# A change to a kernel

A Trainium2 kernel in raw Bass. Each change is traced through the code before it is run; then its result is given, and at the end why.

## The inputs

From the reference program:

~~~python
D_MODEL = 2048
BATCH = 1
SEQ = 256
DEPTH = 1
N_HEADS = 16
HEAD_DIM = 128
ATTN_WIDTH = N_HEADS * HEAD_DIM
MOBA_BLOCK = 256
MOBA_TOPK = 3
Q_CHUNK = 64
CONV_WIDTH = 1024
CONV_KERNEL = 31
D_FF = 5632
LN_EPS = 1e-5
DN_ALPHA = (2 * DEPTH) ** 0.25
DN_BETA = (8 * DEPTH) ** -0.25
IN_SPLITS = [ATTN_WIDTH, ATTN_WIDTH, ATTN_WIDTH, 2 * CONV_WIDTH, D_MODEL, D_MODEL]
IN_COLS = sum(IN_SPLITS)
kernel_name = "moba_conformer_gated_hybrid_deepnorm"
_drawn_inputs = setup_inputs
def setup_inputs(seed: int = 0) -> dict:
    key = jax.random.key(seed)
    ks = jax.random.split(key, 24)
    f32 = jnp.float32
    nrm = lambda k, shape, s: jax.random.normal(k, shape, f32) * s
    gain = lambda k, n: 1.0 + nrm(k, (DEPTH, n), 0.02)
    bias = lambda k, n: nrm(k, (DEPTH, n), 0.02)
    return {
        "x": jax.random.normal(ks[0], (BATCH, SEQ, D_MODEL), f32),
        "ln1_g": gain(ks[1], D_MODEL), "ln1_b": bias(ks[2], D_MODEL),
        "ffn1_wg": nrm(ks[3], (DEPTH, D_MODEL, D_FF), D_MODEL ** -0.5),
        "ffn1_wu": nrm(ks[4], (DEPTH, D_MODEL, D_FF), D_MODEL ** -0.5),
        "ffn1_wd": nrm(ks[5], (DEPTH, D_FF, D_MODEL), DN_BETA * D_FF ** -0.5),
        "w_in": nrm(ks[6], (DEPTH, D_MODEL, IN_COLS), D_MODEL ** -0.5),
        "conv_dw": nrm(ks[7], (DEPTH, CONV_KERNEL, 1, CONV_WIDTH), CONV_KERNEL ** -0.5),
        "conv_db": bias(ks[8], CONV_WIDTH),
        "conv_ln_g": gain(ks[9], CONV_WIDTH), "conv_ln_b": bias(ks[10], CONV_WIDTH),
        "w_conv_out": nrm(ks[11], (DEPTH, CONV_WIDTH, D_MODEL), DN_BETA * CONV_WIDTH ** -0.5),
        "w_attn_out": nrm(ks[12], (DEPTH, ATTN_WIDTH, D_MODEL), DN_BETA * ATTN_WIDTH ** -0.5),
        "w_out": nrm(ks[13], (DEPTH, D_MODEL, D_MODEL), DN_BETA * D_MODEL ** -0.5),
        "ln2_g": gain(ks[14], D_MODEL), "ln2_b": bias(ks[15], D_MODEL),
        "ffn2_wg": nrm(ks[16], (DEPTH, D_MODEL, D_FF), D_MODEL ** -0.5),
        "ffn2_wu": nrm(ks[17], (DEPTH, D_MODEL, D_FF), D_MODEL ** -0.5),
        "ffn2_wd": nrm(ks[18], (DEPTH, D_FF, D_MODEL), DN_BETA * D_FF ** -0.5),
        "ln3_g": gain(ks[19], D_MODEL), "ln3_b": bias(ks[20], D_MODEL),
    }
def setup_inputs(seed=0):
    import zlib
    import numpy as np
    out = dict(_drawn_inputs(seed))
    spreads = {}
    factors = {'ln1_g': 2.681,
     'ln1_b': 2.69,
     'conv_db': 8.0,
     'conv_ln_g': 160.699,
     'conv_ln_b': 168.867,
     'ln2_g': 2.757,
     'ln2_b': 2.718,
     'ln3_g': 24.644,
     'ln3_b': 24.365}
    for name, (base, spread) in spreads.items():
        noise = np.random.default_rng([zlib.crc32(name.encode()), seed]).standard_normal(out[name].shape)
        drawn = base * np.exp(spread * noise) if base else spread * noise
        out[name] = __import__('jax').numpy.asarray(drawn.astype(out[name].dtype))
    for name, factor in factors.items():
        out[name] = (out[name] * factor).astype(out[name].dtype)
    return out
~~~

## The kernel

This version passes the check below. Parts that the changes do not touch are left out, as marked.

~~~python
from contextlib import ExitStack
import numpy as np
import concourse.bass as bass
from concourse import mybir
F32 = mybir.dt.float32
F32R = mybir.dt.float32r
ACT = mybir.ActivationFunctionType
ALU = mybir.AluOpType
AX_X = mybir.AxisListType.X
P = 128
D = 2048
T = 256
TT = T // P
# ... lines 14 to 22 left out
COLS = 512
UK = 2
# ... lines 25 to 29 left out
KD = D // P
# ... lines 31 to 34 left out
UC = KC // UK
NFF = FF // COLS
ND = D // COLS
BLK = COLS // P
# ... lines 39 to 41 left out
SC = 3 * P
STEP = 32
QD = P // STEP
GK = 4
GW = GK * COLS
SLOTS = 6
MIX_SLOTS = 8
ALL_SLOTS = 11
RING = 4
PIECES = KD // GK
PLAIN = 8
A11, A21, A12, A22, S1, S2, S3, S4 = range(8)
BX, BY, BZ, BW = range(4)
PARTS = ((0, 0, 1), (0, 1, 2), (1, 0, 1), (1, 1, 2), (0, 2, 4), (1, 2, 4), (2, 0, 2), (2, 2, 4), (3, 0, 2), (3, 2, 4))
PARTED = 4
WARM = 10
FULL = ("P1a", "P1b", "D1", "D2", "P5a", "P5b", "P6a", "P3a", "P6b", "P3b", "P7a", "P7b", "D3", "P4a", "P2a", "P2b",
        "D4", "P4b")
FIRST = ("P1", "P5", "P2", "u1", "P6", "u3", "P7", "P3", "g1", "D3", "P4", "g3", "D4")
HALF_SOURCE = {"P1": "qa", "P5": "qa", "P6": "qa", "P4": "qa", "P7": "ra", "P3": "ua", "P2": "ga", "u1": "rb", "u3": "ub",
               "g1": "qb", "g3": "gb"}
FULL_LOADS = {"qa": "P4a", "qb": "P4b", "ra": "P7a", "D1": "D1", "ua": "P3a", "D2": "D2", "rb": "P7b", "ub": "P3b",
              "D3": "D3", "gb": "P2b", "ga": "P2a", "D4": "D4"}
FIRST_LOADS = {"qa": "P4", "ra": "P7", "ua": "P3", "ga": "u3", "rb": "u1", "ub": "u3", "qb": "g1", "D3": "D3", "gb": "g3",
               "D4": "D4"}
MIXING = ("P1a", "P1b", "Q1", "Q2", "P5a", "P5b", "P6a", "P3a", "P6b", "P3b", "P7a", "P7b", "Q3", "P4a", "P2a", "P2b",
# ... lines 68 to 81 stand in the diff
CONV_CHUNKS = (U_COL + CC, U_COL, U_COL + CC + COLS, U_COL + COLS)
BLOCK_CHUNKS = tuple((Q_COL + g * COLS, K_COL + g * COLS, V_COL + g * COLS) for g in range(NG)) + (
    (GA_COL + 2 * COLS, GA_COL, GA_COL + COLS), (GA_COL + 3 * COLS, GC_COL, GC_COL + COLS))
BLOCKS = len(BLOCK_CHUNKS)
GATE_CHUNKS = (GC_COL + 2 * COLS, GC_COL + 3 * COLS)
# ... lines 87 to 101 left out
class Groups:
    def __init__(self):
        self.at, self.first, self.load_at, self.row_no, self.sum_no, self.tail = {}, {}, {}, {}, {}, []
        self.block_no, self.full_no = {}, {}
        self.order, self.freed, self.begin, self.rows_end = [], [], {}, []
        n = rows = sums = 0
        for f in range(2):
            if f:
                n, sums = self.mixing(n, sums)
                n, sums = self.output(n, sums)
# ... lines 112 to 149 left out
    def mixing(self, n, sums):
# ... lines 151 to 157 left out
        for g, (q_col, k_col, v_col) in enumerate(BLOCK_CHUNKS):
# ... lines 159 to 161 left out
            for name, last in MIXING_LOADS.items():
                self.load_at["mix", g, name] = len(self.order)
                matrix, p = WEIGHTS.get(name, ("q", int(name[1]) - 1 if name[0] == "Q" else 0))
                self.load("mix", {"g": k_col, "u": v_col, "q": q_col}[matrix], p, self.at["mix", g, last])
            for name in MIXING_SUMS if g <= NG else MIXING_SUMS[:1] + MIXING_SUMS[2:]:
                sums += 1
                self.sum_no["mix", g, "T1b" if g and name == "T3a" else name] = sums
            n += len(MIXING)
        self.first["gates"] = n
        self.begin["gates"] = (n, len(self.order))
        for c, col in enumerate(GATE_CHUNKS):
            for p in range(PIECES):
                self.load_at["gates", PIECES * c + p] = len(self.order)
                self.load("mix", col, p, n)
                n += 1
# ... lines 177 to 200 stand in the diff
    def slots(self):
# ... lines 202 to 215 stand in the diff
            if mix - 2 <= k < mix:
                allowed = (4, 5)
            elif mix + 4 <= k < gates:
                allowed = (0, 1, 2, 3, 4, 6, 7)
            elif gates <= k < outs:
                allowed = (0, 1, 4)
            else:
                allowed = tuple(free)
            x = min(allowed, key=lambda y: free[y])
            where.append(x)
            wait.append(free[x] if free[x] >= 0 else None)
            if mix <= k < outs and x in new:
# ... lines 228 to 236 stand in the diff
            free[x] = self.freed[k]
        return where, wait, count
class Segment:
    def __init__(self, before, n, chunks, iters):
        self.n, self.chunks, self.iters = n, chunks, iters
# ... lines 242 to 253 left out
    def split(self, j):
        return (self.split0 + j) % SPLIT
# ... lines 256 to 275 left out
def build(nc, stream, groups, xT, x, ln, conv_ln, conv_w, conv_b, consts, out):
    attn_out, conv_out = segments()
    UNITS = conv_out.unit(0, ND * UC)
    G = Groups()
    slot_of, slot_wait, slot_count = G.slots()
# ... lines 281 to 288 left out
    with ctx:
# ... lines 290 to 308 left out
        at = [x_at]
# ... lines 310 to 313 left out
        xF_hi = ffn("xF_hi", [P, 8, 2 * GK, P], F32R)
        raw_F_at = at[0]
        xF_lo = ffn("xF_lo", [P, 8, 2 * GK, P], F32R)
        raw_F = place("raw_F", [P, 8, 2 * GK, P], at=raw_F_at)
# ... lines 318 to 321 left out
        g_raw = [place(f"g_raw{x}", [P, GK, COLS], at=raw_at + 4 * GW * x) for x in range(2)]
# ... lines 323 to 350 left out
        at = [c_at - 4 * GW]
        def mix(name, shape, dt=F32):
# ... lines 353 to 361 left out
        at = [res_at]
# ... lines 363 to 382 left out
        acc = ctx.enter_context(nc.psum_tensor("acc", [P, 4, COLS], F32))
        tb = ctx.enter_context(nc.psum_tensor("tb", [P, 4, COLS], F32))
        def sem(name):
            return ctx.enter_context(nc.semaphore(name))
# ... lines 387 to 389 left out
        unit_used = sem("unit_used")
# ... lines 391 to 394 left out
        lhs_lo = sem("lhs_lo")
        x_loaded = [sem(f"x_loaded{q}") for q in range(4)]
        g_loaded = [sem(f"g_loaded{x}") for x in range(ALL_SLOTS)]
        zeros_ready = sem("zeros_ready")
        part_loaded = [sem(f"part_loaded{q}") for q in range(len(PARTS))]
        part_hi = sem("part_hi")
        part_lo = sem("part_lo")
        g_hi_ready = sem("g_hi_ready")
# ... lines 403 to 408 stand in the diff
        t3a_ready = sem("t3a_ready")
        t4a_ready = sem("t4a_ready")
        t4b_ready = sem("t4b_ready")
        kept_out = sem("kept_out")
# ... lines 413 to 420 left out
        x_hi = sem("x_hi")
        x_lo = sem("x_lo")
        s_raw = sem("s_raw")
        s_made = sem("s_made")
# ... lines 425 to 468 left out
        out_rows = sem("out_rows")
# ... lines 470 to 475 left out
        b_ln1 = 0
        b_heads = b_ln1 + 8
        b_convt = b_heads + NG
        b_merge = b_convt + 4
        b_ln2 = b_merge + 2 * ND
# ... lines 481 to 488 left out
        def lo_count(n):
            return n + 1 - PARTED
        def wait_lo(engine, n):
            if n < PARTED:
                engine.wait_ge(part_lo, max(h for h, part in enumerate(PARTS) if part[0] == n) + 1)
            else:
                engine.wait_ge(g_lo_ready, lo_count(n))
# ... lines 496 to 503 left out
        def factors(f):
            return {0: 0, "mix": 1, "out": 2, 1: 3}[f]
# ... lines 506 to 525 left out
        def piece(p, t):
# ... lines 527 to 529 left out
        def out_piece(p, t):
            blocks, rows = slice(GK * p, GK * (p + 1)), slice(t * P, (t + 1) * P)
            return oT_hi[:, blocks, rows], oT_lo[:, blocks, rows]
        def merged_bank(c, t):
            return 2 * t + c % 2
        def source(f, b, name):
            return g_raw[slot_of[G.load_at[f, b, name]]]
# ... lines 537 to 551 left out
        def f32(ap):
            return ap.bitcast(F32)
        block = ctx.enter_context(nc.Block())
        @block.sync
        def _(sp):
            def load(seg, i, j):
                v = seg.before(i, j, RAW)
                if v is not None:
                    sp.wait_ge(lo_ready, v)
                src = stream[bass.ds(seg.unit(i, j), 1)].rearrange("a p n -> p (a n)")
                sp.dma_start(raw[:, seg.raw(j)], src).then_inc(raw_loaded[seg.raw(j)], 16)
# ... lines 563 to 577 left out
            def load_part(h):
                k, first, last = PARTS[h]
# ... lines 580 to 624 left out
            sp.wait_ge(o_stored, 16 * NG)
            for g in range(NG):
                sp.dma_start(oT[:, HG * g:HG * (g + 1)], heads_out[g]).then_inc(o_loaded, 16)
# ... lines 628 to 632 left out
            sp.wait_ge(g_used, NO)
            for k in range(2):
                sp.dma_start(cgb[:, k], conv_ln[k:k + 1].to_broadcast([P, CC])).then_inc(cgb_loaded, 16)
# ... lines 636 to 638 left out
            sp.wait_ge(conv_step, 2 + KC * TAPS)
            sp.wait_ge(acc_out[1], 2 * (u1_attn + 3))
            sp.dma_start(res[:, 0], kept[:, 0]).then_inc(res_loaded, 16)
            load_once(conv_out)
            sp.dma_start(res[:, 1], kept[:, 1]).then_inc(res_loaded, 16)
            slot_free(KO, 4)
            load_group(KO)
            sp.wait_ge(tr_full, t_convt + 4)
            load_group(KO + 1)
            load_group(KO + 2)
            sp.wait_ge(lo_ready, UNITS - 2)
# ... lines 650 to 657 stand in the diff
            for k in range(K1, K2):
                if k in G.behind_out:
                    sp.wait_ge(g_used, N1)
                load_group(k)
# ... lines 662 to 664 left out
            pieces = [(0, slice(p * COLS, (p + 1) * COLS)) for p in range(ND)] + [(1, cols) for cols in LAST_COLS]
            for n, (t, cols) in enumerate(pieces):
                sp.wait_ge(ln_ready, 18 + n + 1)
                sp.dma_start(out[t * P:(t + 1) * P, cols], res[:, t, cols]).then_inc(stored, 16)
            sp.wait_ge(stored, 16 * len(pieces))
        @block.scalar
        def _(act):
            def hi(seg, i, *units):
                for j in units:
                    v = seg.before(i, j, SPLIT)
                    if v is not None:
                        act.wait_ge(unit_used, v)
                    elif j % 2 == 0:
                        act.wait_ge(g_used, max(n for n in range(NO) if n % RING == seg.split(j) // 2) + 1)
                    act.wait_ge(raw_loaded[seg.raw(j)], seg.loaded(i, j))
                    act.activation(w_hi[:, seg.split(j)], raw[:, seg.raw(j)], ACT.Copy).then_inc(hi_ready, 1)
# ... lines 681 to 732 left out
            def factors_hi(f):
                for n, s_n in enumerate((S1, S3, S2, S4)):
                    act.wait_ge(s_made, 4 * factors(f) + n + 1)
                    act.activation(xF_hi[:, s_n], raw_F[:, s_n], ACT.Copy).then_inc(x_hi, 1)
# ... lines 737 to 741 left out
            def split_plain(n, k):
                loaded(k)
                g_split(n, g_raw[slot_of[k]])
            def split(f, b, name, load):
                g_split(G.at[f, b, name], source(f, b, load))
            def split_loaded(f, b, name, load):
                loaded(G.load_at[f, b, load])
                split(f, b, name, load)
            def split_sum(f, b, name, load, total):
                act.wait_ge(t_ready, G.sum_no[f, b, total])
                split(f, b, name, load)
# ... lines 753 to 781 left out
            def first_block(f):
                b = 1
                X, Y, Z, W = (tb[:, bank] for bank in (BX, BY, BZ, BW))
# ... lines 785 to 810 left out
            def full_block(f, b):
                X, Y, Z, W = (bank_sets[b % 2][:, bank] for bank in (BX, BY, BZ, BW))
# ... lines 813 to 1090 left out
            for t in range(TT):
                for half in range(2):
                    block_hi(cT_hi[:, BLK * half:BLK * (half + 1), t * P:(t + 1) * P], 2 * t + half,
                             t_convt + 2 * t + half + 1)
            hi(attn_out, 3, 6, 7)
            def merged_hi(c):
                for t in range(TT):
                    if c < 2:
                        act.wait_ge(tr_full, t_merge + 2 * c + t + 1)
                        act.activation(raw_F[:, (A11, A21)[t], BLK * c:BLK * (c + 1)],
                                       tb[:, merged_bank(c, t)].rearrange("p (b n) -> p b n", b=BLK),
# ... lines 1102 to 1151 stand in the diff
                    loaded(k2 + g)
                    g_split(n2 + g, g_raw[slot_of[k2 + g]])
            after_norm(t_ln2, b_ln2, up_ahead)
            ffn(1)
        @block.vector
        def _(dve):
            steps = [0]
            pieces_done = [0]
            def lo(seg, i, *units):
                for j in units:
                    dve.wait_ge(hi_ready, seg.unit(i, j) + 1)
                    s = seg.split(j)
                    dve.tensor_tensor(w_lo[:, s], raw[:, seg.raw(j)], f32(w_hi[:, s]),
                                      ALU.subtract).then_inc(lo_ready, 1)
            def tile_full(seg, i, c, last, t):
                if t == 0:
                    dve.wait_ge(tile0_full, seg.chunk(i, c) + 1)
                else:
                    dve.wait_ge(unit_used, seg.unit(i, last) + 1)
            def block_lo(dst, hi_part, bank, done):
                dve.wait_ge(lhs_hi, done)
                dve.tensor_tensor(dst, tb[:, bank].rearrange("p (b n) -> p b n", b=BLK), f32(hi_part),
                                  ALU.subtract).then_inc(lhs_lo, 1)
# ... lines 1175 to 1178 left out
            def g_lo_of(n, source):
                dve.wait_ge(g_hi_ready, lo_count(n))
                dve.tensor_tensor(g_lo[:, n % RING], source[:], f32(g_hi[:, n % RING]),
                                  ALU.subtract).then_inc(g_lo_ready, 1)
            def loaded(k):
                dve.wait_ge(g_loaded[slot_of[k]], 16 * (slot_count[k] - sum(slot_of[h] == slot_of[k] for h in range(PARTED))))
            def add(out, a, b):
                dve.tensor_tensor(out[:], a[:], b[:], ALU.add).then_inc(t_ready, 1)
            def lo_group(f, b, name, load):
                g_lo_of(G.at[f, b, name], source(f, b, load))
            def split_done(f, b, name):
                dve.wait_ge(g_lo_ready, lo_count(G.at[f, b, name]))
            def load_done(f, b, name):
                loaded(G.load_at[f, b, name])
# ... lines 1193 to 1221 left out
            def half_sums_before(f, b):
                qa, ra, ua = (source(f, b, name) for name in ("qa", "ra", "ua"))
# ... lines 1224 to 1264 left out
            def full_block(f, b):
                qa, qb, ra, ua, ub, gb = (source(f, b, name) for name in ("qa", "qb", "ra", "ua", "ub", "gb"))
# ... lines 1267 to 1308 left out
            def hidden_lo_last(f):
                for t in range(TT):
                    dve.wait_ge(h_hi, TT * ups(f, NFF - 1) + t + 1)
                    dve.tensor_tensor(last_hidden(hT_lo, t), last_turn(t), f32(last_hidden(hT_hi, t)),
                                      ALU.subtract).then_inc(h_lo, 1)
# ... lines 1314 to 1325 left out
            def stats_last(f, t, c):
                if t == 0:
                    dve.wait_ge(rows_full, ND * f + c + 1)
                else:
                    dve.wait_ge(g_used, G.tail[f] + 2 + c + 1)
                return dve.bn_stats(stats[:, t, c], tail_bank(c, t))
            def factor_sum(f, n):
                m = 4 * factors(f)
                if f == 0:
                    x11, x21 = (x_stage[:, 0:2 * GK, t * P:(t + 1) * P] for t in range(TT))
# ... lines 1336 to 1350 stand in the diff
                dve.tensor_tensor(xF_lo[:, s_n], raw_F[:, s_n], f32(xF_hi[:, s_n]), ALU.subtract).then_inc(x_lo, 1)
            def plain_block_rest(f):
                for g in range(5, 8):
                    g_lo_of(G.first[f, 0] + g, g_raw[slot_of[G.load_at[f, 0, g]]])
                    for m in {5: range(4), 6: (0, 1), 7: (2, 3)}.get(g, ()):
                        if g == 5:
                            factor_sum(f, m)
# ... lines 1358 to 1366 left out
            def finish_stats(t, last, groups):
                dve.wait_ge(ln_step, step(last))
                done = step(dve.bn_aggr(mv[:, t], stats[:, t, 0:groups].rearrange("p a b -> p (a b)")))
                dve.wait_ge(ln_step, done)
                dve.tensor_scalar(var_eps[:, t], mv[:, t, 1:2], EPS, None, ALU.add).then_inc(var_ready, 1)
# ... lines 1372 to 1392 left out
            def norm(n, b0, ahead, last_rows, dst):
                gb = ln_gb[n]
                def piece_lo(m):
                    t, p = NORM_ORDER[m]
                    hi_part, lo_part = dst(p, t)
# ... lines 1398 to 1420 left out
                ahead(4)
                piece_lo(7)
                rs[0] += 2
            def plain_rows(m, t):
# ... lines 1425 to 1431 stand in the diff
            def plain_stats(m, t):
                c = OUT_PLAIN[m]
                dve.wait_ge(acc_out[1], 2 * (u1_end + m) + t + 1)
                return dve.bn_stats(stats[:, t, c], res[:, t, c * COLS:(c + 1) * COLS])
# ... lines 1436 to 1438 left out
            u_cols, g_cols = (slice(c * COLS, (c + 1) * COLS) for c in (OUT_U, OUT_G))
            def u_rows(t):
                bank, n, behind = ((BZ, 2, "P3b"), (BW, 3, "P5b"))[t]
                dve.wait_ge(forked, forks("out", 0, n))
                dve.scalar_tensor_tensor(out=res[:, t, u_cols], in0=res[:, t, u_cols], scalar=ALPHA, in1=act_sb[:, t],
                                         op0=ALU.mult, op1=ALU.subtract).then_inc(u_scaled, 1)
                dve.wait_ge(g_used, G.at["out", 0, behind] + 1)
                dve.wait_ge(u_scaled, t + 1)
                dve.tensor_tensor(res[:, t, u_cols], res[:, t, u_cols], acc[:, bank], ALU.add).then_inc(out_rows, 1)
            def g_rows(t):
                dve.wait_ge(g_used, G.at["out", 0, ("P2b", "P4b")[t]] + 1)
                dve.scalar_tensor_tensor(out=res[:, t, g_cols], in0=res[:, t, g_cols], scalar=ALPHA, in1=acc[:, (BY, BX)[t]],
                                         op0=ALU.mult, op1=ALU.add).then_inc(out_rows, 1)
            def pair_stats(n, t, c):
                dve.wait_ge(out_rows, n)
                dve.bn_stats(stats[:, t, c], res[:, t, c * COLS:(c + 1) * COLS])
            rs = [0]
            def part_low(h):
                k, first, last = PARTS[h]
# ... lines 1458 to 1490 left out
            def norm_first(gb):
                def piece_lo(m):
                    t, p = NORM_ORDER[m]
                    hi_part, lo_part = piece(p, t)
                    block_lo(lo_part, hi_part, 2 * t + p % 2, b_ln1 + m + 1)
                last = [stats_last(0, 0, c) for c in range(ND)][-1]
# ... lines 1497 to 1756 left out
            def merge(c):
                for t in range(TT):
                    tile_full(conv_out, 0, c, UC * (c + 1) - 1, t)
                    dve.tensor_tensor(sig_c[:, c, t], sig_c[:, c, t], acc[:, t], ALU.mult).then_inc(acc_out[0], 1)
                for t in range(TT):
                    dve.wait_ge(acc_out[0], 2 * (u0_convo + c) + t + 1)
                    dve.tensor_tensor(sig_a[:, c, t], sig_a[:, c, t], sig_c[:, c, t], ALU.add).then_inc(merged, 1)
            def merged_lo(c):
                for t in range(TT):
                    blocks, rows = slice(BLK * c, BLK * (c + 1)), slice(t * P, (t + 1) * P)
                    block_lo(oT_lo[:, blocks, rows], oT_hi[:, blocks, rows], merged_bank(c, t),
                              b_merge + 2 * c + t + 1)
            lo(conv_out, 0, 0, 1, 2, 3)
            attn_rows(ND)
            lo(conv_out, 0, 4, 5, 6, 7)
            merge(0)
# ... lines 1773 to 1840 stand in the diff
                    g_lo_of(n2 + g, g_raw[slot_of[k2 + g]])
            norm(1, b_ln2, up_ahead, mix_last_rows, piece)
            ffn(1)
            gb = ln_gb[2]
            finish_stats(0, [stats_last(1, 0, c) for c in range(ND)][-1], ND)
# ... lines 1846 to 1866 left out
        def _(pool):
# ... lines 1868 to 1880 left out
            def add_from_hbm(f, b, onto, name, ready):
                k = G.load_at[f, b, name]
                pool.dma_start(out=source(f, b, onto)[:].rearrange("p k n -> p (k n)"), in_=groups[k],
                               accum_op=ALU.add).then_inc(ready, 16)
# ... lines 1885 to 1918 left out
            def mixing_sums(g):
# ... lines 1920 to 1929 left out
                if g:
                    pool.wait_ge(t_ready, G.sum_no[f, g, "T1a"])
                    add_from_hbm(f, g, "ra", "ua", t3a_ready)
                if heads:
                    pool.wait_ge(t_ready, G.sum_no[f, g, "T1b"])
                k = G.load_at[f, g, "rb"]
                pool.wait_ge(g_loaded[slot_of[k]], 16 * (slot_count[k] - sum(slot_of[h] == slot_of[k] for h in range(PARTED))))
                add_from_hbm(f, g, "rb", "ub", t3b_ready)
                pool.wait_ge(g_lo_ready, lo_count(G.at[f, g, "P6a"]))
                add_from_hbm(f, g, "qa", "ga", t4a_ready)
                pool.wait_ge(g_lo_ready, lo_count(G.at[f, g, "P6b"]))
                add_from_hbm(f, g, "qb", "gb", t4b_ready)
            pool.wait_ge(t_ready, G.sum_no[0, 1, "T1"])
# ... lines 1943 to 1948 left out
                mixing_sums(g)
                if 0 < g <= NG:
                    store_heads(g - 1)
            for n in range(2, 4):
# ... lines 1953 to 1965 stand in the diff
                add_from_hbm(f, g, "qb", "gb", t4b_ready)
            out_sums()
            for n in range(4, 6):
                power(n)
# ... lines 1970 to 1973 left out
        def _(pe):
# ... lines 1975 to 1982 left out
            def chunk(seg, i, j0, n, pair, x, use, groups=None, after={}, ready={}):
                for units in groups or groups_of(n):
                    for t in range(TT):
# ... lines 1986 to 1990 left out
                        for j in units:
# ... lines 1992 to 1995 left out
                            for b in range(UK):
                                mm = product(acc[:, 2 * pair + t], x, UK * j + b, rows, seg.split(j0 + j), b,
# ... lines 1998 to 2004 left out
            def turn(bank, blocks):
                for n, b in enumerate(blocks):
                    mm = pe.transpose(tb[:, bank, n * P:(n + 1) * P], b, ident[:])
# ... lines 2008 to 2012 left out
            def wait_lhs(n):
                return lambda: pe.wait_ge(lhs_lo, n)
            def mm3(bank, x_hi_ap, x_lo_ap, n, blk, begin, end):
                pe.matmul(bank, x_hi_ap, g_hi[:, n % RING, blk], start=begin, stop=False, skip_group_check=True)
                pe.matmul(bank, x_hi_ap, g_lo[:, n % RING, blk], start=False, stop=False, skip_group_check=True)
                return pe.matmul(bank, x_lo_ap, g_hi[:, n % RING, blk], start=False, stop=end, skip_group_check=True)
            def product_group(f, b, name, bank, factor, half=0, begin=False):
                n = G.at[f, b, name]
                wait_lo(pe, n)
                for blk in range(GK):
                    mm = mm3(bank, xF_hi[:, factor, GK * half + blk], xF_lo[:, factor, GK * half + blk], n, blk,
                             begin and blk == 0, blk == GK - 1)
                mm.then_inc(g_used, 1)
            def plain_group(f, b, name, banks, p, second=None):
                n = G.at[f, b, name]
                wait_lo(pe, n)
                for t in range(TT):
                    if t and second:
                        second()
                    for blk in range(GK):
                        mm = mm3(banks[t], piece(p, t)[0][:, blk], piece(p, t)[1][:, blk], n, blk, False, blk == GK - 1)
# ... lines 2034 to 2039 left out
            def plain_chunk(n, banks, ready={}, after={}, bank_free=None, piece=piece):
                for pair in ((0, 1), (2, 3)):
                    for t in range(TT):
                        if bank_free and pair[0] == 0:
                            bank_free(t)
                        for p in pair:
                            if t == 0:
                                wait_lo(pe, n + p)
                            for half in range(2):
                                if (2 * p + half, t) in ready:
                                    ready[(2 * p + half, t)]()
                                for blk in (2 * half, 2 * half + 1):
                                    mm = mm3(banks[t], piece(p, t)[0][:, blk], piece(p, t)[1][:, blk], n + p, blk,
                                             p == 0 and blk == 0, p == PIECES - 1 and blk == GK - 1)
                                if t == 1 and half == 1:
                                    mm.then_inc(g_used, 1)
                                if (2 * p + half, t) in after:
                                    after[(2 * p + half, t)]()
# ... lines 2058 to 2061 left out
            def first_chunk():
# ... lines 2063 to 2066 left out
                for h, (g, first, last) in enumerate(PARTS):
# ... lines 2068 to 2080 left out
                    for t in range(TT):
                        for blk in range(first, last):
                            mm = high_low(banks[g % 2][t], piece(p, t)[0][:, blk], g, blk)
# ... lines 2084 to 2102 left out
            def wait_fork(f, b, n):
                pe.wait_ge(forked, forks(f, b, n))
# ... lines 2105 to 2122 left out
            def first_block(f):
                b = 1
                X, Y, Z, W = (tb[:, bank] for bank in (BX, BY, BZ, BW))
# ... lines 2126 to 2141 left out
            def full_block(f, b):
                X, Y, Z, W = (bank_sets[b % 2][:, bank] for bank in (BX, BY, BZ, BW))
# ... lines 2144 to 2259 left out
            def outputs(g, pair):
                pe.wait_ge(pT_ready, HG * g + 3 + pair)
                pe.wait_ge(v_out, 2 * g + 2)
                for h in (2 * pair, 2 * pair + 1):
# ... lines 2264 to 2266 left out
                    mm = pe.matmul(o[:, P:T], vt[:, 1, cols], pT[:, h, T:SC], start=False, stop=True)
# ... lines 2268 to 2270 left out
            def mixing_block(g):
                f = "mix"
                heads = 0 < g <= NG
                X, Y, Z, W = (acc[:, bank] for bank in (BX, BY, BZ, BW))
# ... lines 2275 to 2320 left out
            after, ready = turns_behind(0, b_ln1)
# ... lines 2322 to 2340 left out
            def turn_conv_out(half):
                pe.wait_ge(conv_step, BLK * TAPS * (half + 1) + 2)
# ... lines 2343 to 2351 left out
            chunk(attn_out, 0, 0, UD, 1, oT_parts, u1_attn, ready={(0, 0): wait_lhs(b_convt)})
# ... lines 2353 to 2355 left out
            def turn_merged(c):
                for t in range(TT):
                    pe.wait_ge(merged, 2 * c + t + 1)
                    if c >= 2:
                        pe.wait_ge(lhs_lo, b_merge + 2 * (c - 2) + t + 1)
                        pe.wait_ge(s_raw, 4 + 2 * (c - 2) + t + 1)
                    turn(merged_bank(c, t), [sig_a[:, c, t, n * P:(n + 1) * P] for n in range(BLK)])
            for c in range(ND):
# ... lines 2364 to 2372 stand in the diff
                for blk in range(GK):
                    if factor < S1:
                        t, p = ((0, 0), (1, 0), (0, 2), (1, 2))[factor]
                        x_hi_ap, x_lo_ap = (part[:, blk] for part in out_piece(p + half, t))
                    else:
                        x_hi_ap, x_lo_ap = (part[:, factor, GK * half + blk] for part in (xF_hi, xF_lo))
                    mm = mm3(bank, x_hi_ap, x_lo_ap, n, blk, begin and blk == 0, blk == GK - 1)
                mm.then_inc(g_used, 1)
            def out_pair():
# ... lines 2382 to 2413 stand in the diff
                            wait_lo(pe, n + p)
                        hi_part, lo_part = out_piece(p, t)
                        for blk in range(GK):
                            mm = mm3(acc[:, 2 + t], hi_part[:, blk], lo_part[:, blk], n + p, blk, p == 0 and blk == 0,
                                     p == PIECES - 1 and blk == GK - 1)
                        if t == 1:
                            mm.then_inc(g_used, 1)
                            if p >= 2:
                                turn_piece(p - 2, 10, b_ln2)
                        elif p == PIECES - 1:
                            mm.then_inc(out_full, 1)
            out_pair()
            last_out()
            after, ready = turns_behind(10, b_ln2)
# ... lines 2428 to 2476 left out
~~~

## The check

Each version is built for the chip and then run in the instruction-level simulator with its race detector on. The run must end, and the outputs must be finite and agree with the reference within bounds. A version can fail by a data race, a semaphore race, a deadlock, NaN or inf, wrong values, a read of memory that it has not written, or a refusal by the build. The simulator fills memory that was never written with NaN and refuses most reads of bytes that still belong to an earlier tile.

## Change 1, to the kernel above

~~~diff
--- before.py
+++ after.py
@@ -68,14 +68,17 @@
           "P4b", "Q4")
 MIXING_LOADS = {"qa": "P4a", "qb": "P4b", "ra": "P7a", "Q1": "Q1", "ua": "P3a", "Q2": "Q2", "rb": "P7b", "ub": "P3b",
                 "Q3": "Q3", "ga": "P2a", "gb": "P2b", "Q4": "Q4"}
-OUT_PAIR = ("P1a", "P1b", "P5a", "P5b", "P6a", "P3a", "P6b", "P3b", "P7a", "P7b", "P2a", "P2b", "P4a", "P4b")
-OUT_LOADS = {"qa": "P4a", "qb": "P4b", "ra": "P7a", "rb": "P7b", "ua": "P3a", "ub": "P3b", "ga": "P2a", "gb": "P2b"}
+OUT = ("a0", "a1", "P1a", "P1b", "a2", "a3", "P2a", "P2b", "P5a", "P5b", "P6a", "P3a", "P6b", "P3b", "P7a", "P7b", "P4a", "P4b",
+       "b0", "b1", "b2", "b3")
+OUT_LOADS = {"a0": "a0", "a1": "a1", "qa": "P4a", "qb": "P4b", "a2": "a2", "ra": "P7a", "rb": "P7b", "a3": "a3", "ga": "P2a",
+             "gb": "P2b", "ua": "P3a", "ub": "P3b", "b0": "b0", "b1": "b1", "b2": "b2", "b3": "b3"}
 WEIGHTS = {"qa": ("g", 0), "qb": ("g", 1), "ga": ("g", 2), "gb": ("g", 3), "ra": ("u", 0), "rb": ("u", 1), "ua": ("u", 2),
            "ub": ("u", 3)}
 FULL_SUMS = ("T1a", "T3a", "T2a", "T2b", "T4b")
 HALF_SUMS = (("T1", "T2", "T4"), ("T1", "T3", "T2", "T4"))
 MIXING_SUMS = ("T1a", "T3a", "T2a", "T2b")
-OUT_SUMS = ("T1a", "T2a", "T2b")
+OUT_SUMS = ("T2a", "T2b")
+OUT_FACTORS = (S1, S2, S4, S3)
 OUT_PLAIN = (0, 3)
 OUT_U, OUT_G = 1, 2
 Q_COL, K_COL, V_COL, U_COL, GA_COL, GC_COL = 0, D, 2 * D, 3 * D, 3 * D + 2 * CC, 4 * D + 2 * CC
@@ -177,24 +180,21 @@
         return n, sums
     def output(self, n, sums):
         self.begin["out"] = (n, len(self.order))
-        n = self.output_plain(n, 0)
         self.number("out", 0, True)
-        for m, name in enumerate(OUT_PAIR):
+        for m, name in enumerate(OUT):
             self.at["out", 0, name] = n + m
         for name, last in OUT_LOADS.items():
             self.load_at["out", 0, name] = len(self.order)
-            matrix, p = WEIGHTS[name]
-            self.load("out", (OUT_G, OUT_U)["gu".index(matrix)] * COLS, p, self.at["out", 0, last])
+            if name in WEIGHTS:
+                matrix, p = WEIGHTS[name]
+                c = (OUT_G, OUT_U)["gu".index(matrix)]
+            else:
+                c, p = OUT_PLAIN["ab".index(name[0])], int(name[1])
+            self.load("out", c * COLS, p, self.at["out", 0, last])
         for name in OUT_SUMS:
             sums += 1
             self.sum_no["out", 0, name] = sums
-        return self.output_plain(n + len(OUT_PAIR), 1), sums
-    def output_plain(self, n, m):
-        self.first["out", m] = n
-        for p in range(PIECES):
-            self.load_at["plain out", m, p] = len(self.order)
-            self.load("out", OUT_PLAIN[m] * COLS, p, n + p)
-        return n + PIECES
+        return n + len(OUT), sums
     def load(self, matrix, col, piece, last):
         self.order.append((matrix, col, piece))
         self.freed.append(last)
@@ -202,14 +202,16 @@
         where, wait, count, seen = [], [], [], [0] * ALL_SLOTS
         mix, gates, outs, ffn1 = (self.begin[x][1] for x in ("mix", "gates", "out", 1))
         end = self.begin["mix"][0]
-        self.behind_ffn, self.behind_norm, self.behind_out = [], [], []
+        self.behind_ffn, self.behind_norm, self.behind_conv, self.behind_out = [], [], [], []
         free = {x: n - SLOTS for n, x in enumerate((0, 1, 4, 5, 2, 3))}
         for k in range(self.begin["end"][1]):
             if k == mix:
                 free.update({6: end, 7: end, 2: end + 4, 3: end + 4})
                 new = {6, 7, 2, 3}
             if k == outs:
-                free = {x: n - 7 for n, x in enumerate((4, 5, 10, 0, 1, 8, 9))}
+                first = self.begin["out"][0]
+                free = {**{x: n - 5 for n, x in enumerate((4, 5, 10, 0, 1))}, 8: first + 1, 9: first + 1}
+                new = {8, 9}
             if k == ffn1:
                 free = {**{x: free[x] for x in (4, 5, 0, 1)}, 2: self.begin[1][0], 3: self.begin[1][0]}
                 new = {2, 3}
@@ -228,9 +230,9 @@
                 new.remove(x)
                 (self.behind_norm if x in (2, 3) else self.behind_ffn).append(k)
                 wait[-1] = None
-            if k >= ffn1 and x in new:
+            if k >= outs and x in new:
                 new.remove(x)
-                self.behind_out.append(k)
+                (self.behind_out if k >= ffn1 else self.behind_conv).append(k)
                 wait[-1] = None
             seen[x] += 1
             count.append(seen[x])
@@ -403,6 +405,7 @@
         g_lo_ready = sem("g_lo_ready")
         g_used = sem("g_used")
         t_ready = sem("t_ready")
+        t1a_ready = sem("t1a_ready")
         t1b_ready = sem("t1b_ready")
         t3_first = sem("t3_first")
         t3b_ready = sem("t3b_ready")
@@ -650,8 +653,9 @@
             load_group(KO + 3)
             sp.wait_ge(lo_ready, UNITS)
             load_group(KO + 4)
-            sp.wait_ge(unit_used, UNITS)
             for k in range(KO + 5, K1):
+                if k in G.behind_conv:
+                    sp.wait_ge(unit_used, UNITS)
                 load_group(k)
             sp.wait_ge(g_used, G.at["out", 0, "P7b"] + 1)
             load_gb(1, ln_gb[1])
@@ -1102,50 +1106,57 @@
                                        ACT.Copy).then_inc(s_raw, 1)
                     block_hi(oT_hi[:, BLK * c:BLK * (c + 1), t * P:(t + 1) * P], merged_bank(c, t),
                              t_merge + 2 * c + t + 1)
-            def split_out(m, p):
-                split_plain(G.first["out", m] + p, G.load_at["plain out", m, p])
+            def split_out(name):
+                split_loaded("out", 0, name, name)
+            def out_factor_hi(n):
+                act.wait_ge(s_made, 4 * factors("out") + n + 1)
+                act.activation(xF_hi[:, OUT_FACTORS[n]], raw_F[:, OUT_FACTORS[n]], ACT.Copy).then_inc(x_hi, 1)
             def save_out(t, behind):
                 fork("out", 0, act_sb[:, t], acc[:, BX], behind)
             def out_pair():
                 f, g = "out", 0
-                split_loaded(f, g, "P1a", "qa")
-                split_loaded(f, g, "P1b", "qb")
-                factors_hi(f)
-                split_sum(f, g, "P5a", "qa", "T1a")
+                split_out("a2")
+                out_factor_hi(0)
+                split_out("a3")
+                out_factor_hi(1)
                 fork(f, g, acc[:, BY], acc[:, BX], "P1b")
+                split_loaded(f, g, "P2a", "ga")
+                out_factor_hi(2)
+                split_loaded(f, g, "P2b", "gb")
+                out_factor_hi(3)
+                act.wait_ge(t1a_ready, 16)
+                split(f, g, "P5a", "qa")
                 act.wait_ge(t1b_ready, fulls(f, g) - 16 * NG)
                 split(f, g, "P5b", "qb")
                 split_sum(f, g, "P6a", "qa", "T2a")
                 split_loaded(f, g, "P3a", "ua")
+                split_sum(f, g, "P6b", "qb", "T2b")
                 act.wait_ge(acc_out[1], 2 * (u1_end + 1))
                 fork(f, g, acc[:, BZ], acc[:, BW], "P5b")
-                split_sum(f, g, "P6b", "qb", "T2b")
                 split_loaded(f, g, "P3b", "ub")
                 act.wait_ge(t3a_ready, 16 * BLOCKS)
                 split(f, g, "P7a", "ra")
                 act.wait_ge(t3b_ready, fulls(f, g))
                 split(f, g, "P7b", "rb")
                 save_out(0, "P6b")
-                split_loaded(f, g, "P2a", "ga")
-                split_loaded(f, g, "P2b", "gb")
-                save_out(1, "P7b")
                 act.wait_ge(t4a_ready, fulls(f, g))
                 split(f, g, "P4a", "qa")
                 act.wait_ge(t4b_ready, 16 * (BLOCKS + 1))
                 split(f, g, "P4b", "qb")
+                save_out(1, "P7b")
             hi(conv_out, 0, *range(12))
             merged_hi(0)
             hi(conv_out, 0, 12, 13, 14, 15)
             merged_hi(1)
-            split_out(0, 0)
-            split_out(0, 1)
+            split_out("a0")
+            split_out("a1")
             merged_hi(2)
-            split_out(0, 2)
+            split_loaded("out", 0, "P1a", "qa")
+            split_loaded("out", 0, "P1b", "qb")
             merged_hi(3)
-            split_out(0, 3)
             out_pair()
             for p in range(PIECES):
-                split_out(1, p)
+                split_out(f"b{p}")
             n2, k2 = G.first[1, 0], G.load_at[1, 0, 0]
             def up_ahead(n):
                 for g in ((0, 1), (2,), (), (3,), (4,))[n]:
@@ -1336,15 +1347,31 @@
                     x12, x22 = (x_stage[:, 2 * GK:4 * GK, t * P:(t + 1) * P] for t in range(TT))
                 else:
                     if n == 0:
-                        dve.wait_ge(lhs_lo, {"mix": b_ln1, "out": b_merge, 1: b_ln2}[f] + 8)
+                        dve.wait_ge(lhs_lo, {"mix": b_ln1, 1: b_ln2}[f] + 8)
                         dve.wait_ge(s_raw, m)
-                    x11, x21 = (raw_F[:, A11], raw_F[:, A21]) if f == "out" else (raw_F[:, S2], raw_F[:, S3])
+                    x11, x21 = raw_F[:, S2], raw_F[:, S3]
                     x12, x22 = (tb[:, 2 * t:2 * t + 2].rearrange("p a (b n) -> p (a b) n", b=BLK) for t in range(TT))
                 if n:
                     dve.wait_ge(s_made, m + n)
                 out, a, b, op = ((S1, x21, x22, ALU.subtract), (S3, x11, x21, ALU.subtract),
                                  (S2, raw_F[:, S1], x11, ALU.subtract), (S4, x12, raw_F[:, S2], ALU.add))[n]
                 dve.tensor_tensor(raw_F[:, out], a, b, op).then_inc(s_made, 1)
+            def out_factor_sum(n):
+                m = 4 * factors("out")
+                if n == 0:
+                    dve.wait_ge(lhs_lo, b_merge + 8)
+                    dve.wait_ge(s_raw, m)
+                else:
+                    dve.wait_ge(s_made, m + n)
+                x11, x21 = raw_F[:, A11], raw_F[:, A21]
+                x12, x22 = (tb[:, 2 * t:2 * t + 2].rearrange("p a (b n) -> p (a b) n", b=BLK) for t in range(TT))
+                a, b, op = ((x21, x22, ALU.subtract), (raw_F[:, S1], x11, ALU.subtract), (x12, raw_F[:, S2], ALU.add),
+                            (x11, x21, ALU.subtract))[n]
+                dve.tensor_tensor(raw_F[:, OUT_FACTORS[n]], a, b, op).then_inc(s_made, 1)
+            def out_factor_lo(n):
+                s_n = OUT_FACTORS[n]
+                dve.wait_ge(x_hi, 7 + 4 * factors("out") + n + 1)
+                dve.tensor_tensor(xF_lo[:, s_n], raw_F[:, s_n], f32(xF_hi[:, s_n]), ALU.subtract).then_inc(x_lo, 1)
             def factor_lo(f, n):
                 s_n = (S1, S3, S2, S4)[n]
                 dve.wait_ge(x_hi, 7 + 4 * factors(f) + n + 1)
@@ -1425,7 +1452,7 @@
                 if m and t == 0:
                     dve.wait_ge(out_full, 1)
                 else:
-                    dve.wait_ge(g_used, G.first["out", m] + PIECES)
+                    dve.wait_ge(g_used, G.at["out", 0, ("a3", "b3")[m]] + 1)
                 cols = slice(OUT_PLAIN[m] * COLS, (OUT_PLAIN[m] + 1) * COLS)
                 dve.scalar_tensor_tensor(out=res[:, t, cols], in0=res[:, t, cols], scalar=ALPHA, in1=acc[:, 2 + t],
                                          op0=ALU.mult, op1=ALU.add).then_inc(acc_out[1], 1)
@@ -1773,68 +1800,66 @@
             lo(conv_out, 0, 8, 9, 10, 11)
             merged_lo(0)
             merge(1)
-            def lo_out(m, p):
-                g_lo_of(G.first["out", m] + p, g_raw[slot_of[G.load_at["plain out", m, p]]])
+            def lo_out(name):
+                lo_group("out", 0, name, name)
             def out_pair():
                 f, g = "out", 0
-                qa, qb, ra, rb, ua, ub = (source(f, g, name) for name in ("qa", "qb", "ra", "rb", "ua", "ub"))
-                lo_group(f, g, "P1a", "qa")
+                qa, qb, ua, ub = (source(f, g, name) for name in ("qa", "qb", "ua", "ub"))
                 lo_group(f, g, "P1b", "qb")
-                for n in range(4):
-                    factor_sum(f, n)
-                load_done(f, g, "ra")
-                split_done(f, g, "P1a")
-                add(qa, qa, ra)
-                factor_lo(f, 0)
+                out_factor_sum(0)
+                lo_out("a2")
+                out_factor_sum(1)
+                lo_out("a3")
+                out_factor_sum(2)
+                out_factor_lo(0)
+                lo_group(f, g, "P2a", "ga")
+                out_factor_lo(1)
+                out_factor_sum(3)
+                lo_group(f, g, "P2b", "gb")
+                out_factor_lo(2)
                 lo_group(f, g, "P5a", "qa")
-                factor_lo(f, 1)
-                factor_lo(f, 2)
                 load_done(f, g, "ua")
                 split_done(f, g, "P5a")
                 add(qa, qa, ua)
                 plain_rows(0, 0)
                 plain_rows(0, 1)
                 lo_group(f, g, "P5b", "qb")
-                factor_lo(f, 3)
                 lo_group(f, g, "P6a", "qa")
                 load_done(f, g, "ub")
                 split_done(f, g, "P5b")
                 add(qb, qb, ub)
                 lo_group(f, g, "P3a", "ua")
                 lo_group(f, g, "P6b", "qb")
+                out_factor_lo(3)
                 lo_group(f, g, "P3b", "ub")
                 lo_group(f, g, "P7a", "ra")
                 lo_group(f, g, "P7b", "rb")
-                lo_group(f, g, "P2a", "ga")
+                g_rows(0)
+                lo_group(f, g, "P4a", "qa")
                 u_rows(0)
-                lo_group(f, g, "P2b", "gb")
-                lo_group(f, g, "P4a", "qa")
+                lo_group(f, g, "P4b", "qb")
                 u_rows(1)
-                lo_group(f, g, "P4b", "qb")
             lo(conv_out, 0, 12, 13, 14, 15)
             merged_lo(1)
             merge(2)
-            lo_out(0, 0)
-            lo_out(0, 1)
+            lo_out("a0")
+            lo_out("a1")
             merged_lo(2)
             merge(3)
-            lo_out(0, 2)
+            lo_group("out", 0, "P1a", "qa")
             merged_lo(3)
-            lo_out(0, 3)
             dve.wait_ge(res_loaded, 48)
             out_pair()
-            lo_out(1, 0)
+            lo_out("b0")
             for t in range(TT):
                 plain_stats(0, t)
-            lo_out(1, 1)
-            g_rows(0)
-            lo_out(1, 2)
+            lo_out("b1")
             g_rows(1)
-            lo_out(1, 3)
-            for t in range(TT):
-                pair_stats(t + 1, t, OUT_U)
-            for t in range(TT):
-                pair_stats(t + 3, t, OUT_G)
+            lo_out("b2")
+            for n, t, c in ((1, 0, OUT_G), (2, 0, OUT_U), (3, 1, OUT_U)):
+                pair_stats(n, t, c)
+            lo_out("b3")
+            pair_stats(4, 1, OUT_G)
             n2, k2 = G.first[1, 0], G.load_at[1, 0, 0]
             def up_ahead(n):
                 for g in ((0, 1), (2,), (), (3,), (4,))[n]:
@@ -1953,13 +1978,14 @@
                 power(n)
             def out_sums():
                 f, g = "out", 0
+                pool.wait_ge(g_lo_ready, lo_count(G.at[f, g, "P1a"]))
+                add_from_hbm(f, g, "qa", "ra", t1a_ready)
                 pool.wait_ge(g_lo_ready, lo_count(G.at[f, g, "P1b"]))
                 add_from_hbm(f, g, "qb", "rb", t1b_ready)
-                pool.wait_ge(t_ready, G.sum_no[f, g, "T1a"])
-                add_from_hbm(f, g, "ra", "ua", t3a_ready)
-                k = G.load_at[f, g, "rb"]
-                pool.wait_ge(g_loaded[slot_of[k]], 16 * (slot_count[k] - sum(slot_of[h] == slot_of[k] for h in range(PARTED))))
-                add_from_hbm(f, g, "rb", "ub", t3b_ready)
+                for name, onto, ready in (("ra", "ua", t3a_ready), ("rb", "ub", t3b_ready)):
+                    k = G.load_at[f, g, name]
+                    pool.wait_ge(g_loaded[slot_of[k]], 16 * slot_count[k])
+                    add_from_hbm(f, g, name, onto, ready)
                 pool.wait_ge(g_lo_ready, lo_count(G.at[f, g, "P6a"]))
                 add_from_hbm(f, g, "qa", "ga", t4a_ready)
                 pool.wait_ge(g_lo_ready, lo_count(G.at[f, g, "P6b"]))
@@ -2364,9 +2390,15 @@
                 chunk(conv_out, 0, c * UC, UC, 0, cT_parts, u0_convo + c, ready={(0, 0): wait_lhs(b_merge)} if c == 0 else {},
                       after={(3, 0): lambda: turn_merged(c - 1)} if c else {})
             pe.wait_ge(acc_out[1], 2 * u1_end)
-            plain_chunk(G.first["out", 0], (acc[:, 2], acc[:, 3]), piece=out_piece,
-                        ready={(0, 0): wait_lhs(b_merge + 4), (4, 0): wait_lhs(b_ln2)},
-                        after={(3, 0): lambda: turn_merged(ND - 1)})
+            def out_plain(p, t, begin, end):
+                n = G.at["out", 0, f"a{p}"]
+                hi_part, lo_part = out_piece(p, t)
+                if t == 0:
+                    wait_lo(pe, n)
+                for blk in range(GK):
+                    mm = mm3(acc[:, 2 + t], hi_part[:, blk], lo_part[:, blk], n, blk, begin and blk == 0, end and blk == GK - 1)
+                if t == 1:
+                    mm.then_inc(g_used, 1)
             def out_product(name, bank, factor, half, begin=False):
                 n = G.at["out", 0, name]
                 wait_lo(pe, n)
@@ -2382,32 +2414,43 @@
                 f, g = "out", 0
                 X, Y, Z, W = (acc[:, bank] for bank in (BX, BY, BZ, BW))
                 made = 7 + 4 * factors(f)
+                pe.wait_ge(lhs_lo, b_merge + 4)
+                out_plain(0, 0, True, False)
+                out_plain(1, 0, False, False)
+                turn_merged(ND - 1)
+                out_plain(0, 1, True, False)
+                out_plain(1, 1, False, False)
                 pe.wait_ge(acc_out[0], 2 * u0_mix)
                 out_product("P1a", X, A11, 0, begin=True)
                 out_product("P1b", X, A11, 1)
+                pe.wait_ge(lhs_lo, b_ln2)
+                for t in range(TT):
+                    out_plain(2, t, False, False)
+                    out_plain(3, t, False, True)
+                wait_fork(f, g, 0)
+                out_product("P2a", Y, A12, 0)
+                out_product("P2b", Y, A12, 1)
                 pe.wait_ge(x_lo, made + 1)
                 pe.wait_ge(acc_out[1], 2 * (u1_end + 1))
                 out_product("P5a", W, S1, 0, begin=True)
                 out_product("P5b", W, S1, 1)
-                wait_fork(f, g, 0)
-                pe.wait_ge(x_lo, made + 3)
+                pe.wait_ge(x_lo, made + 2)
                 out_product("P6a", X, S2, 0)
                 wait_fork(f, g, 1)
-                pe.wait_ge(x_lo, made + 4)
+                pe.wait_ge(x_lo, made + 3)
                 out_product("P3a", Z, S4, 0)
                 out_product("P6b", X, S2, 1)
                 out_product("P3b", Z, S4, 1)
                 wait_fork(f, g, 2)
+                pe.wait_ge(x_lo, made + 4)
                 out_product("P7a", X, S3, 0)
                 out_product("P7b", X, S3, 1)
-                out_product("P2a", Y, A12, 0)
-                out_product("P2b", Y, A12, 1)
                 wait_fork(f, g, 3)
                 out_product("P4a", X, A22, 0)
                 out_product("P4b", X, A22, 1)
             def last_out():
-                n = G.first["out", 1]
-                pe.wait_ge(out_rows, TT)
+                n = G.at["out", 0, "b0"]
+                pe.wait_ge(out_rows, 1 + TT)
                 for t in range(TT):
                     for p in range(PIECES):
                         if t == 0:
~~~

### Trace

**Step 1. The diff, in order.**
- `OUT`/`OUT_LOADS` replace `OUT_PAIR`: one list of 22 uses and 16 loads.
- `OUT_SUMS` loses T1a. `OUT_FACTORS` is new.
- `output` numbers uses and loads; `output_plain` goes.
- `slots`: slots 8 and 9 become free at `first + 1` and go to `behind_conv`.
- `t1a_ready` is a new semaphore.
- sync: `unit_used` wait only ahead of the `behind_conv` loads.
- scalar: order of splits, factor highs and forks.
- vector: factor sums and lows in the new order, `g_rows`/`u_rows`, stats counts.
- pool `out_sums`: qa+=ra from HBM; new loop for ra+=ua and rb+=ub with a changed `g_loaded` wait.
- tensor: `out_plain`, new product order, `last_out` waits for `1 + TT`.

**Step 2. Use and load numbers.** Let F be the first use number. Uses: a0 F, a1 F+1, P1a F+2, P1b F+3, a2 F+4, a3 F+5, P2a F+6, P2b F+7, P5a F+8, P5b F+9, P6a F+10, P3a F+11, P6b F+12, P3b F+13, P7a F+14, P7b F+15, P4a F+16, P4b F+17, b0..b3 F+18..F+21. Loads from KO: a0, a1, qa, qb, a2, ra, rb, a3, ga, gb, ua, ub, b0..b3.

**Step 3. Slots by hand.** `free` starts as 4:-5, 5:-4, 10:-3, 0:-2, 1:-1, 8:F+1, 9:F+1.
- a0→4, a1→5, qa→10, qb→0, a2→1.
- ra: the smallest is slot 4 at F. It is then free at F+14.
- rb: 5, 8 and 9 tie at F+1 and the first in dict order is 5. It is then free at F+15.
- a3→8, ga→9 (both in `new`), gb→1 (F+4), ua→8 (F+5), ub→9 (F+6).
- b0→1 (F+7), b1→8 (F+11), b2→9 (F+13), b3→4 (F+14).

**Step 4. Do slots 8 and 9 lose their guard?** They are the first loads into them, KO+7 and KO+8; `if k in G.behind_conv: sp.wait_ge(unit_used, UNITS)` stands ahead of both. KO+5 and KO+6 use 4 and 5, whose recorded waits are uses F and F+1. Closed by the `behind_conv` branch.

**Step 5. T1a through HBM.** Pool waits `lo_count(G.at[..."P1a"])`. The low split of P1a waits for its high split, so both readers of qa are finished before the accumulate. The scalar split of P5a waits `t1a_ready` 16, and the vector low split waits for that high. The new semaphore has one incrementing DMA. Closed.

**Step 6. Factors.** The order is S1, S2, S4, S3. S2 = S1 - x11 waits `s_made` m+1; S4 = x12 - S2 waits m+2; S3 is last. `x_lo` counts 1..4 follow that order, and PE asks for +1 at P5 (S1), +2 at P6 (S2), +3 at P3 (S4), +4 at P7 (S3). These match. The removed `lhs_lo`/`s_raw` waits of the "out" case reappear in `out_factor_sum(0)`.

**Step 7. PSUM.** `out_plain` begins acc bank 2 at a0, t=0, and bank 3 at a0, t=1; a2 and a3 continue, with nothing else opening a group in those banks. P5a restarts W only after `acc_out[1]` reaches `2 * (u1_end + 1)`, which is both `plain_rows`. P2a writes Y after fork 0. `g_rows(0)` reads Y after P2b's `g_used`. No later product touches Y. `last_out` needs three `out_rows`: G t0, U t0, U t1, so banks 2 and 3 are read by then. The stats counts 1, 2, 3, 4 match that order.

**Step 8. Pool's changed wait.** The removed line for rb was `16 * (slot_count[k] - sum(slot_of[h] == slot_of[k] for h in range(PARTED)))`. The new one is `pool.wait_ge(g_loaded[slot_of[k]], 16 * slot_count[k])`. Does the subtraction matter here? At the start, `free` orders slots 0, 1, 4, 5, 2, 3, so loads 0..3 occupy 0, 1, 4 and 5. These four are the PARTED groups, loaded by `load_part` with their own `part_loaded` semaphores. `seen` still counts them. So `g_loaded[4]` and `g_loaded[5]` trail `slot_count` by one load. Vector's printed `loaded` makes exactly this subtraction. The body of `load_part` is left out, but the separate semaphores and every retained count agree.

ra is in slot 4 and rb in slot 5, so the subtraction would be 1 for both. Let ra have count c. Its load brings `g_loaded[4]` to 16(c-1); pool asks for 16c.

**Step 9. Can a later load supply the missing 16?** The next load into slot 4 is b3, whose recorded wait is use F+14, P7a, so `g_used` must be F+15. PE's P7a needs `wait_lo`, hence vector's low split of P7a, hence scalar's high split. Scalar first runs `act.wait_ge(t3a_ready, 16 * BLOCKS)`. Mixing supplies t3a only for nonzero g, BLOCKS-1 increments of 16; the last 16 comes from pool's ra accumulate, which follows the blocked wait. The cycle is pool → `g_loaded[4]` → b3 load → P7a → `t3a_ready` → pool. No load from another slot raises this semaphore.

**Step 10. Is that point reached?** Pool's earlier waits are P1a and P1b low splits, both supplied. Scalar passes P5a, P5b, P6a, P3a, P6b, fork 1 and P3b without t3a or t4a: T2a and T2b are vector adds whose ua and ub loads wait only on F+5 and F+6, with the correct counts. Everything then halts at the split of P7a. The rb wait on slot 5 would have the same shortage, needing a second-FFN load.

**Step 11. Operands.** The accumulates are issued from GpSimd, which the Trainium skill's DMA page requires of accumulating DMAs. The `onto`/`name` swap of loop variables still passes ra as target and ua as source.

**Step 12. Weighing.** The orderings checked hold, and no race was found on the way to P7a. The overlarge wait on slot 4 closes a cycle on every schedule. The forecast is a run in which pool waits forever on `g_loaded[4]` and scalar on `t3a_ready`.

Verdict before the run: it deadlocks (chance of passing: 3 in 100).

### Result

The version deadlocked.

~~~text
DeadlockException: Deadlock detected!
simulate(): machine quiescent with 10 timeline(s) still parked — deadlock:
  Core 0: ACT waits for PL, PL waits for SP, SP waits for DVE, DVE waits for ACT.
  The program has branches, so an instruction said to be still to come may never run.
  Core 0: ACT is stuck at I-2998 (EventSemaphore, just before kernel.py:724): t3a_ready (Sem149) is 80 and must be >= 96. PL I-7453 (DMACopy, kernel.py:1908) would add 16, but PL is stuck at it.
  Core 0: PL is stuck at I-7453 (DMACopy, kernel.py:1908): g_loaded4 (Sem121) is 544 and must be >= 560. SP I-767 (DMACopy, kernel.py:579) would add 16, but SP is stuck at it; 23 more instructions would add to it.
  Core 0: SP is stuck at I-767 (DMACopy, kernel.py:579): g_lo_ready (Sem142) is 331 and must be >= 332. DVE I-6207 (TensorTensor, kernel.py:1192) would add 1, but DVE is stuck at it; 196 more instructions would add to it.
  Core 0: DVE is stuck at I-6207 (TensorTensor, kernel.py:1192): g_hi_ready (Sem141) is 331 and must be >= 332. ACT I-2999 (Activation, kernel.py:724) would add 1, but comes 1 instruction after I-2998, where ACT is stuck; 196 more instructions would add to it.
  Core 0: PE is stuck at I-14
~~~

## Trying a fix

Steps 8 and 9 found this: `g_loaded4` stays at 544 while PL asks for 560, one PARTED load too many. ACT holds `t3a_ready` at 80 of 96; SP waits for `g_lo_ready` 332, not step 9's `g_used`. The PE line is cut. Restoring the subtraction serves `ra` and `rb`.

~~~diff
--- before.py
+++ after.py
@@ -1985,5 +1985,5 @@
                 for name, onto, ready in (("ra", "ua", t3a_ready), ("rb", "ub", t3b_ready)):
                     k = G.load_at[f, g, name]
-                    pool.wait_ge(g_loaded[slot_of[k]], 16 * slot_count[k])
+                    pool.wait_ge(g_loaded[slot_of[k]], 16 * (slot_count[k] - sum(slot_of[h] == slot_of[k] for h in range(PARTED))))
                     add_from_hbm(f, g, name, onto, ready)
                 pool.wait_ge(g_lo_ready, lo_count(G.at[f, g, "P6a"]))
~~~

The slot 4 wait becomes 544, already reached, so the `ra` accumulate raises `t3a_ready` to 96 and P7a can be split; `rb` in slot 5 gets the same correction. The next load into either slot follows its last split, so the count still names the right load. The remaining risk is the unrun stretch from P7a through `last_out` and the reordered row sums, whose waits and banks agree as printed. Chance of passing: 84 in 100.

The patched version passed the check.

The run bears out that the subtraction is enough: the patched version ran to its end in the simulator with its values within bounds; it was not run on a chip. It cures the fault, asking only for the loads that arrive, and gives up no overlap and no other part of the change. One line serves `ra` and `rb`, so neither correction was tested alone. The try says that ACT holds `t3a_ready` at 80; ACT only waits for it, and PL's stuck `ra` accumulate is what would raise it. What the try says of the next load into either slot rests on the left-out body of `load_group`; the message shows that wait for slot 4 alone.

## Why change 1 failed

The deciding rule comes from the code: a semaphore wait may count only increments that can arrive before the work held behind it. Before the change pool's wait for rb had the subtraction, and ra's accumulate waited on T1a instead, which followed vector's `load_done` of ra with the same correction. A chip would hang too, because the same semaphore waits form the cycle.

The trace in hindsight. The trace's forecast was right, by the right cause. Step 8 decided it, with step 9 closing the cycle.

Step 9 is false where it says "so `g_used` must be F+15". SP waits for `g_lo_ready`, and PE is not in the cycle that the message names. That claim rested on the left-out `load_group` body. Step 6 is also false where it writes "S4 = x12 - S2": the printed tuple is `(x12, raw_F[:, S2], ALU.add)`, a sum; the waits it names are right, and the verdict does not rest on the sign.

Step 8 leaned on the left-out body of `load_part`; the failing run bears out its one-load surplus for slot 4, and the `BLOCKS`-1 count of step 9. The failing run never reached pool's wait on slot 5; the patched version passed it with the correction.

To carry over. When a semaphore wait on a reused slot is rewritten or newly added, recount which loads really increment that semaphore, and carry over any correction that the other waits on it apply.
